# A change to a kernel

A Trainium2 kernel in Tile. Each change is traced through the code before it is run; then its result is given, and at the end why.

## The inputs

From the reference program:

~~~python
D_MODEL = 1024
BATCH = 1
SEQ = 1024
DEPTH = 1
PLE_DIM = 256
NORM_EPS = 1e-6
S5_WIDTH = 512
S5_GROUP = 16
S5_GROUPS = S5_WIDTH // S5_GROUP
S5_STATE = 64
S5_DT_MIN = 1e-3
S5_DT_MAX = 1e-1
LRU_WIDTH = 1280
LRU_HEADS = 10
LRU_HEAD_DIM = LRU_WIDTH // LRU_HEADS
LRU_C = 8.0
CONV_WIDTH = 4
IN_SPLITS = (
    S5_WIDTH,
    2 * S5_WIDTH,
    2 * S5_WIDTH + LRU_WIDTH,
    2 * S5_WIDTH + 2 * LRU_WIDTH,
    2 * S5_WIDTH + 2 * LRU_WIDTH + D_MODEL,
)
IN_COLS = 2 * S5_WIDTH + 2 * LRU_WIDTH + 2 * D_MODEL
kernel_name = 'hybrid_s5_rglru_gated_parallel'
~~~

The reference program's inputs, by name, type and shape:

~~~text
x: float32 [1, 1024, 1024]
p: float32 [1, 1, 1024, 256]
g_pre: float32 [1, 1024]
w_in: float32 [1, 1024, 5632]
s5_a_re: float32 [1, 32, 64]
s5_a_im: float32 [1, 32, 64]
s5_log_dt: float32 [1, 32]
s5_b_re: float32 [1, 32, 64, 16]
s5_b_im: float32 [1, 32, 64, 16]
s5_c_re: float32 [1, 32, 16, 64]
s5_c_im: float32 [1, 32, 16, 64]
s5_d: float32 [1, 512]
w_glu: float32 [1, 512, 1024]
w_bs: float32 [1, 512, 1024]
conv_w: float32 [1, 4, 1280]
conv_b: float32 [1, 1280]
lru_w_a: float32 [1, 10, 128, 128]
lru_b_a: float32 [1, 1280]
lru_w_x: float32 [1, 10, 128, 128]
lru_b_x: float32 [1, 1280]
lru_lambda: float32 [1, 1280]
w_bl: float32 [1, 1280, 1024]
w_out: float32 [1, 1024, 1024]
g_post: float32 [1, 1024]
w_ple: float32 [1, 256, 1024]
w_ple_gate: float32 [1, 1024, 1024]
~~~

## The kernel

This version passes the check below. Parts that the changes do not touch are left out, as marked.

~~~python
import math
from contextlib import ExitStack
import concourse.bass as bass
import concourse.tile as tile
from concourse import mybir
from concourse._compat import with_exitstack
from concourse.masks import make_identity
F32 = mybir.dt.float32
F32R = mybir.dt.float32r
I32 = mybir.dt.int32
AF = mybir.ActivationFunctionType
ALU = mybir.AluOpType
PSUM = bass.MemoryType.PSUM
DRAM = bass.MemoryType.DRAM
P = 128
NT = 1024
HT = 512
ND = 8
NS = 4
NL = 10
# ... lines 21 to 26 left out
CPAR = (("g_pre", 8), ("g_post", 8), ("lam", 10), ("b_a", 10), ("b_x", 10), ("conv_b", 10), ("conv_w", 40))
SPAR = (("a_re", 48), ("a_im", 48), ("log_dt", 48), ("d_skip", 32), ("b", 1024), ("c", 1024))
PARTS = ("A11", "S2", "A12", "S3", "S1", "A22", "S4")
def weight_plan():
    blocks, quads = [], []
    def chunk(names):
        first = len(blocks)
        blocks.extend(names)
        return (first, len(names))
    def cut(c):
        for o in range(0, c[1], 4):
            quads.append(("plain", c, o, min(4, c[1] - o)))
    def col(name, m, ks):
        return [(name, k, m) for k in ks]
    def plain(names):
        for o in range(0, len(names), 8):
            cut(chunk(names[o:o + 8]))
    def pairs(name, rows, nk, parts=PARTS):
        h = nk // 2
        lo, hi = range(h), range(h, nk)
        c0 = chunk([b for ks in (lo, hi) for r in rows for b in col(name, r[0], ks)])
        c1 = chunk([b for ks in (lo, hi) for r in rows for b in col(name, r[1], ks)])
        for part in parts:
            quads.append((part, c0, c1, 4))
    for m in range(0, ND, 2):
        plain(col("w_ple", m, range(2)) + col("w_ple", m + 1, range(2)))
    for m in range(0, NS, 2):
        for ks in (range(4), range(4, ND)):
            plain(col("w_in", m, ks) + col("w_in", m + 1, ks))
    for m in (*range(36, 44), *range(28, 36), 4, 5):
        plain(col("w_in", m, range(ND)))
    def gated(m, head):
        c = chunk(col("w_in", m, range(ND)))
        quads.append(("plain", c, 0, 4))
        if head >= 0:
            plain([("w_a", head, 0), ("w_x", head, 0)])
        quads.append(("plain", c, 4, 4))
    for m in range(NL):
        gated(8 + m, m - 1)
        plain(col("w_in", 18 + m, range(ND)))
    gated(6, NL - 1)
# ... lines 68 to 75 stand in the diff
        elif d > 1:
            for ks in (range(0, 8), range(8, 10)):
                plain(col("w_bl", d, ks))
    for d in range(0, ND, 4):
        pairs("w_bs", [(d, d + 1), (d + 2, d + 3)], NS)
    def outs(m, ks):
        cut(chunk(col("w_out", m, ks) + col("w_out", m + 2, ks)))
    lo, hi = range(4), range(4, 8)
    for m, ks in ((0, lo), (4, lo), (0, hi)):
        outs(m, ks)
    for m in range(0, ND, 2):
        c0, c1 = (chunk(col("w_out", m + i, range(ND))) for i in range(2))
        quads.extend((part, c0, c1, 4) for part in ("O2", "S3", "S1", "O4" if m else "S4"))
    for m, ks in ((1, hi), (5, hi), (4, hi)):
        outs(m, ks)
    cs = [chunk(col("w_ple_gate", m, range(ND))) for m in range(ND)]
    for h in range(2):
        if not h:
            for ks in (lo, hi):
                cut(chunk(col("w_ple_gate", 0, ks) + col("w_ple_gate", 1, ks)))
# ... lines 96 to 100 left out
def chunk_users():
    last, begun = {}, {}
    for i, q in enumerate(QUADS):
        for c in q[1:2] if q[0] == "plain" else q[1:3]:
            if q[0] in FIRST or q[0] == "plain" and q[2] == 0:
# ... lines 106 to 109 left out
class Weights:
    RING = 6
    RAW = 4
    def __init__(self, ctx, tc, src):
        self.nc = tc.nc
        self.src = src
        self.rawp = ctx.enter_context(tc.tile_pool(name="wraw", bufs=self.RAW))
        self.tmp = ctx.enter_context(tc.tile_pool(name="wtmp", bufs=1))
        self.ring = ctx.enter_context(tc.tile_pool(name="wring", bufs=self.RING))
        self.raws = {}
        self.live = [[], []]
# ... lines 121 to 123 left out
        self.done = []
# ... lines 125 to 129 left out
            t = self.tmp.tile([P, 2 * P], F32, tag="rawg", name=f"wraw{self.loads}")
        else:
            t = self.rawp.tile([P, 8 * P], F32, tag="raw", name=f"wraw{self.loads}")
# ... lines 133 to 147 left out
    def sum(self, upto):
        G = self.nc.gpsimd
        while len(self.ready) <= min(upto, len(QUADS) - 1):
# ... lines 151 to 162 left out
            if q[0] == "plain":
                _, c, o, n = q
# ... lines 165 to 178 left out
    def make(self, upto):
        nc = self.nc
        while len(self.done) <= min(upto, len(QUADS) - 1):
            i = len(self.done)
            self.sum(i)
            src, n = self.ready[i]
            t = self.ring.tile([P, 2, 4, P], F32R, tag="q", name=f"wq{i}")
            hi = t[:, 0].rearrange("p b m -> p (b m)")[:, :n * P]
            lo = t[:, 1].rearrange("p b m -> p (b m)")[:, :n * P]
            nc.scalar.activation(hi, src, AF.Copy)
            self.owed.append((i, lo, src, hi))
            self.done.append(t)
    def lows(self, upto):
        while self.owed and self.owed[0][0] <= upto:
            _, lo, src, hi = self.owed.pop(0)
            self.nc.vector.tensor_tensor(lo, src, hi.bitcast(F32), ALU.subtract)
    def next(self):
        self.make(self.pos)
        self.lows(self.pos)
        t = self.done[self.pos]
        n = QUADS[self.pos][3]
        self.pos += 1
        return [(t[:, 0, b, :], t[:, 1, b, :]) for b in range(n)]
    def ahead(self, held=1):
        n = self.pos + self.RING - 1 - held
        self.make(n)
        self.lows(n - 1)
        self.fetch(n + 8)
        self.sum(n + 2)
# ... lines 208 to 217 left out
):
    nc = tc.nc
    V, S, G, T = nc.vector, nc.scalar, nc.gpsimd, nc.tensor
    const = ctx.enter_context(tc.tile_pool(name="const", bufs=1))
    dram = ctx.enter_context(tc.tile_pool(name="dram", bufs=1, space=DRAM))
    px = ctx.enter_context(tc.tile_pool(name="px", bufs=2, space=PSUM))
    wide_ctx = ExitStack()
    pw2 = wide_ctx.enter_context(tc.tile_pool(name="pw2", bufs=3, space=PSUM))
    W = Weights(ctx, tc, w)
    pages = ctx.enter_context(tc.tile_pool(name="pages", bufs=1))
    page_pool = {i: pages for i in range(14)}
    def page(i, name, dt=F32R):
        return page_pool[i].tile([P, 2 * NT], dt, tag=f"pg{i}", name=name)
    ple_d = dram.tile([ND, P, NT], F32, name="ple_d")
    sgl_d = dram.tile([ND, P, NT], F32, name="sgl_d")
    sgs_d = dram.tile([ND, P, NT], F32, name="sgs_d")
    sil_d = dram.tile([NS, P, NT], F32, name="sil_d")
    ms_d = dram.tile([ND, P, NT], F32, name="ms_d")
    yl_d = dram.tile([P, NT], F32, name="yl_d")
    u_d = dram.tile([NS, 8, 16, 8, P], F32, name="u_d")
    y_d = dram.tile([NS, 8, 16, 8, P], F32, name="y_d")
# ... lines 239 to 243 left out
    ones = cst([P, P], "ones", 1.0)
# ... lines 245 to 255 left out
    gpre, gpost, conv_w, conv_b, b_a, b_x = (
        cp[n] for n in ("g_pre", "g_post", "conv_w", "conv_b", "b_a", "b_x"))
    HALF = [slice(0, HT), slice(HT, NT)]
    def split(hi, lo, src, eng=None):
        S.activation(hi, src, AF.Copy)
        (eng or V).tensor_tensor(lo, src, hi.bitcast(F32), ALU.subtract)
    def three(ps, wb, xb, start, stop, more=False):
        (wh, wl), (xh, xl) = wb, xb
        T.matmul(ps, wh, xh, start=start, stop=False, skip_group_check=more)
        T.matmul(ps, wh, xl, start=False, stop=False, skip_group_check=more)
        T.matmul(ps, wl, xh, start=False, stop=stop, skip_group_check=more)
    def bank(name):
        return pp.tile([P, HT], F32, tag="pp", name=name)
    def wide(name):
        return pw2.tile([P, NT], F32, tag="pw2", name=name)
    bg = []
    def tick():
        for g in list(bg):
            if next(g, bg) is bg:
                bg.remove(g)
    def drain():
        while bg:
            tick()
    def plain(nk, rhs, name, halves=(0, 1), wblocks=None):
        ps = {h: bank(f"ps_{name}_{h}") for h in halves}
        k = 0
        while k < nk:
            if wblocks is None:
                W.ahead()
            for wb in (wblocks or W.next()):
                for h in halves:
                    three(ps[h], wb, rhs(k, h), k == 0, k == nk - 1)
                k += 1
            if wblocks is None:
                tick()
        return ps
    def two(nk, rhs, name, pre=lambda k: None, ps=None):
        if ps is None:
            ps = [[bank(f"ps_{name}{t}_{h}") for h in range(2)] for t in range(2)]
        for k0 in range(0, nk, 4):
            wb = W.next()
            if k0 + 4 <= nk:
                wb += W.next()
            n = len(wb) // 2
            for k in range(k0, k0 + n):
                pre(k)
                if k % 2 == 0:
                    W.ahead(2)
                for t in range(2):
                    for h in range(2):
# ... lines 306 to 322 stand in the diff
        def run(op, banks, start):
            W.ahead()
            q = W.next()
            for i in rng:
                for k in range(kh):
                    three(banks[i], q[i * kh + k], ops[op](k), start and k == 0, k == kh - 1, not start)
            tick()
        def banks(n):
            return [bank(f"{name}{n}{i}") for i in rng]
        xs = banks("X")
        run("B11", xs, True)
        for i in rng:
            S.activation(u2[i], xs[i], AF.Copy)
        post()
        ys = banks("Y")
        run("T2", ys, True)
        for i in rng:
            V.tensor_tensor(u2[i], u2[i], ys[i], ALU.add)
        post()
        run("B21", xs, False)
        for i in rng:
            done(i, "11", xs[i])
        post()
        mid = [("T3", banks("Z"), "21", "T4"), ("T1", banks("W"), "12", "B22")]
        c22 = [dest(i, "22") for i in rng]
        for n, (op, bs, _, _) in enumerate(mid):
            run(op, bs, True)
            for i in rng:
                V.tensor_tensor(c22[i], c22[i] if n else u2[i], bs[i], ALU.add)
                if n:
                    done(i, "22", c22[i])
            post()
        for n, (_, bs, which, op) in enumerate(mid):
            run(op, bs, False)
            for i in rng:
                c = dest(i, which)
                c = u2[i] if n and c is None else c
                V.tensor_tensor(c, u2[i], bs[i], ALU.add)
                done(i, which, c)
            post()
    def build_ops(q, ops, lo_eng):
        q11, q12, q21, q22 = q
        split(*ops["B11"], q11, lo_eng())
        split(*ops["B22"], q22, lo_eng())
        yield
        V.tensor_tensor(q11, q12, q11, ALU.subtract)
        V.tensor_tensor(q12, q22, q12, ALU.subtract)
        V.tensor_tensor(q22, q22, q11, ALU.subtract)
        split(*ops["T2"], q22, lo_eng())
        yield
        split(*ops["B21"], q21, lo_eng())
        V.tensor_tensor(q21, q21, q22, ALU.subtract)
        split(*ops["T3"], q12, lo_eng())
        yield
# ... lines 377 to 387 stand in the diff
        V.tensor_scalar(var, ps[:, :nch], 1.0 / (ND * P), EPS, ALU.mult, ALU.add)
        S.activation(sd, var, AF.Sqrt)
        V.reciprocal(r, sd)
        V.tensor_tensor(t, r, r, ALU.mult)
        V.tensor_tensor(t, t, var, ALU.mult)
        V.tensor_scalar(t, t, -0.5, 1.5, ALU.mult, ALU.add)
        V.tensor_tensor(r, r, t, ALU.mult)
        diag = diag.rearrange("p (c t) -> p c t", c=nch)
        for h in range(n // HT):
            pb = px.tile([P, HT], F32, tag="px", name=f"psb_{name}_{h}")
            for c in range(4):
                cc = 4 * h + c
                V.tensor_scalar(diag[:, cc, :], ident, r[:, cc:cc + 1], None, ALU.mult)
            yield
            for c in range(4):
                cc = 4 * h + c
                T.matmul(pb[:, c * P:(c + 1) * P], ones, diag[:, cc, :], start=True, stop=True)
            res.append(pb)
        yield
    def pexp(take, src, n):
        x0, kf, q, e, m1 = (take(n) for _ in range(5))
# ... lines 409 to 413 left out
        V.tensor_scalar(kf, kf, MAGIC, None, ALU.subtract)
# ... lines 415 to 429 left out
        V.tensor_scalar(q, sc, 0.5, None, ALU.subtract)
# ... lines 431 to 444 left out
    def quarter(t):
        return t.rearrange("p (k n) -> p k n", n=HT)
# ... lines 447 to 450 left out
    prob = pctx.enter_context(tc.tile_pool(name="prob", bufs=1))
    pro = pctx.enter_context(tc.tile_pool(name="pro", bufs=1))
    x_half = [pool.tile([P, 4, NT], F32, name=f"xt{i}") for i, pool in enumerate((pro, prob))]
    def xt(k, s=slice(0, NT)):
        return x_half[k // 4][:, k % 4, s]
    def two_rows(i, name, dt=F32):
        return page(i, name, dt).rearrange("p (k n) -> p k n", k=2)
    sdp = two_rows(9, "sdp")
    ssq = sdp[:, 0]
# ... lines 460 to 462 left out
    scratch = page(8, "scratch", F32)
    NPAR = sum(n for _, n in SPAR)
    NPT = NPAR - 2048
    pt = scratch[:, :NPT]
    braw = page(7, "braw", F32)
    ET = mybir.EngineType
    ctx.enter_context(tc.manual_schedule(engines={ET.PE, ET.DVE, ET.Activation, ET.Pool}))
# ... lines 470 to 481 left out
    def load_x(ks):
        for k in ks:
            nc.sync.dma_start(xt(k), x[k * P:(k + 1) * P, :])
    W.fetch(0)
    for k in range(2):
        for h in range(2):
            nc.sync.dma_start(pf[:, k, HALF[h]], p[k * P:(k + 1) * P, HALF[h]])
    nc.sync.dma_start(cp_t, cpar)
    nc.sync.dma_start(pt, spar[:, :NPT])
    W.fetch(1)
    load_x(range(0, 3))
    W.fetch(2)
    load_x(range(3, 6))
# ... lines 495 to 506 stand in the diff
    pw_r, pw_i = pw[:, 0], pw[:, 1]
    bb_1, bb_2 = g32(bb[:, 0]), g32(bb[:, 1])
    S.activation(d_skip, pt[:16, NPT - 32:], AF.Copy)
    def s5_params():
        used = [NPT]
        def take(n):
            used[0] += n
            assert used[0] <= 2 * NT
            return scratch[:, used[0] - n:used[0]]
# ... lines 516 to 523 left out
        ex1, _ = yield from pexp(take, ex_in, 58)
# ... lines 525 to 573 left out
        S.activation(sn, ph, AF.Sin, scale=0.5)
        S.activation(cs, ph, AF.Sin, scale=-0.5, bias=halfpi)
# ... lines 576 to 616 left out
        G.tensor_tensor(zi, zi, tz, ALU.subtract)
        G.tensor_tensor(zi, zi, den, ALU.mult)
        def wide(t, sign):
            if sign:
                s_ = take(32)
                G.tensor_tensor(s_, t, sgn.to_broadcast([P, 32]), ALU.mult)
                t = s_
            return t.unsqueeze(2).to_broadcast([P, 32, 16])
        b1, b2, bt = (g32(braw[:, 512 * j:512 * j + 512]) for j in range(3))
        yield
        zrb, zis = wide(zr, False), wide(zi, True)
        G.tensor_tensor(bb_1, b1, zrb, ALU.mult)
        G.tensor_tensor(bt, b2, zis, ALU.mult)
        G.tensor_tensor(bb_1, bb_1, bt, ALU.subtract)
        yield
        zib, zrs = wide(zi, False), wide(zr, True)
# ... lines 633 to 637 left out
    def prep_steps(n):
        for _ in range(n):
            next(prep, None)
    def prep_exp(n):
        for _ in range(n):
            if not seen:
                seen.extend(["exp"] * (next(prep) == "exp"))
    def prep_until(mark):
        while next(prep, mark) != mark:
            pass
# ... lines 648 to 666 stand in the diff
        if m == 7:
            prep_exp(100)
            next(stats)
        ps = wide(f"ps_ple{m}")
        for k in range(2):
# ... lines 672 to 685 stand in the diff
        pass
    hq = {n: [quarter(page(i0 + j, f"h{n}{j}")) for j in range(2)]
          for n, i0 in (("B11", 0), ("B21", 4), ("B12", 10), ("B22", 12))}
    def hplain(k, h):
        hi, lo = hq[f"B{1 + k // 4}{1 + h}"]
        return hi[:, k % 4, :], lo[:, k % 4, :]
    def h_hi(k):
        for h in range(2):
            xs = xt(k, HALF[h])
            V.scalar_tensor_tensor(xs, xs, gpre[:, k:k + 1], rb[h], ALU.mult, ALU.mult)
            S.activation(hplain(k, h)[0], xs, AF.Copy)
    def h_build(k):
        if k == 0:
            h_hi(0)
        elif 0 < k < ND - 1:
# ... lines 701 to 707 stand in the diff
            prep_until("den")
    def u_out(m, ps, tile):
        for h in range(2):
            up = tile(h).rearrange("p (j k) -> p j k", j=8)
            S.activation(up.rearrange("p j k -> p k j"), ps[h].rearrange("p (k j) -> p k j", j=8), AF.Copy)
            nc.sync.dma_start(
                u_d[m].rearrange("g c j k -> (g c) j k")[:, :, 64 * h:64 * h + 64], up)
    ups = quarter(page(9, "ups", F32))
    def pair_of(name):
        return [[t[:, HALF[h]] for h in range(2)] for t in (wide(f"ps_{name}{i}") for i in range(2))]
    for t, ps in enumerate(two(ND, hplain, "u0", h_build, pair_of("u0"))):
        u_out(t, ps, lambda h: ups[:, 2 * t + h, :])
    def prep_rest():
        for _ in range(2):
# ... lines 722 to 724 left out
        for _ in prep:
            pass
    bg.append(prep_rest())
    u2, u3 = two(ND, hplain, "u2", ps=pair_of("u2"))
    u_out(2, u2, lambda h: pro.tile([P, HT], F32, tag=f"up{h}", name=f"up{h}"))
    drain()
    pctx.close()
    ev = s5x.enter_context(tc.tile_pool(name="ev", bufs=2))
    wk = s5x.enter_context(tc.tile_pool(name="wk", bufs=1))
# ... lines 734 to 739 left out
    def s5_table(hb):
        i0 = 2 * hb
        tt = wk.tile([P, 2, 2, P], F32, tag="tt", name=f"tt{hb}", bufs=2)
# ... lines 743 to 746 left out
        for m in range(7):
# ... lines 748 to 751 left out
            dst = tt[:, :, :, n:2 * n]
# ... lines 753 to 771 left out
    def s5_main(hb, table, before):
        b, i0, g0 = hb // 2, 2 * hb, 4 * (hb % 2)
# ... lines 774 to 795 left out
        ps = px.tile([P, HT], F32, tag="px", name=f"pwin{hb}")
# ... lines 797 to 802 left out
        ps = px.tile([P, HT], F32, tag="px", name=f"pkt{hb}")
# ... lines 804 to 811 left out
        pin = px.tile([P, 2, 2, P], F32, tag="px", name=f"pin{hb}")
# ... lines 813 to 817 left out
        for g2 in range(2):
            for r in range(2):
                S.activation(pq[64 * g2:64 * g2 + 64, r], pin[64 * r:64 * r + 64, :, g2, :], AF.Copy)
# ... lines 821 to 826 left out
        V.tensor_tensor(q[:, 1], ta[:, 1], tb[:, 0], ALU.subtract)
# ... lines 828 to 833 left out
        next(table, None)
# ... lines 835 to 839 left out
        for g2 in range(2):
            s = slice(64 * g2, 64 * g2 + 64)
            V.tensor_tensor(q[:64, :, g2, 1:], ta[s, 0, :, :e], tb[s, 1, :, :e], ALU.subtract)
            V.tensor_tensor(q[64:, :, g2, 1:], ta[s, 1, :, :e], tb[s, 0, :, :e], ALU.add)
        next(table, None)
        yield
        def finish():
            for _ in table:
                pass
            ysb = wk.tile([P, 4, P], F32, tag="ysb", name=f"ysb{hb}")
            ps = px.tile([P, HT], F32, tag="px", name=f"py{hb}")
            for g in range(4):
                o_ = ps[:, g * P:(g + 1) * P]
                T.matmul(o_, toep[:, g, :], U[:, g, :], start=True, stop=False)
                T.matmul(o_, ca[:, g, 1:9, :].rearrange("p d c -> p (d c)"), q[:, g // 2, g % 2, :],
                         start=False, stop=True)
            S.activation(ysb.rearrange("p g k -> p (g k)"), ps, AF.Gelu_apprx_tanh)
            nc.sync.dma_start(y_d[b][:, :, g0:g0 + 4].rearrange("j c g k -> (j c) g k"), ysb)
        return finish
    def s5_all():
        yield from s5_table(0)
        s5_out_weights(0)
        before = lambda: None
        for hb in range(8):
# ... lines 864 to 871 stand in the diff
            V.tensor_tensor(t, t, ps, ALU.mult)
        nc.sync.dma_start(dst, t)
    def ev_tile(name):
        return ev.tile([P, NT], F32, tag="c", name=name)
    def u_last():
        up = ev_tile("up3")
        u_out(3, u3, lambda h: up[:, HALF[h]])
        yield
    bg.append(u_last())
    bg.append(s5_all())
    for m in range(ND):
        light(36 + m, sgl_d[m], False, ev_tile)
    for m in range(ND):
        light(28 + m, sgs_d[m], False, ev_tile)
    for m in range(2):
        light(4 + m, sil_d[m], True, ev_tile)
    drain()
    s5x.close()
    lctx = ExitStack()
    l1 = lctx.enter_context(tc.tile_pool(name="l1", bufs=1))
    yl_home = {m: i for m, i in enumerate((2, 3, 6, 7, 8, 9, 4, 5, 10, 11))}
    yl, yl_raw = {}, {}
    def yl_page(m):
        t = page(yl_home[m], f"yl{m}", F32).rearrange("p (s n) -> p s n", s=2)
        yl[m] = t.bitcast(F32R)
        return t
    def lru_head(m):
        w_ = [conv_w[:, 4 * m + j:4 * m + j + 1] for j in range(4)]
        c = l1.tile([P, NT], F32, tag="c", name=f"c{m}", bufs=2)
        g = l1.tile([P, NT], F32, tag="g", name=f"g{m}", bufs=2)
        r, i, ta, sq = (l1.tile([P, NT], F32, tag=n, name=f"{n}{m}") for n in ("r", "i", "ta", "sq"))
        chl = l1.tile([P, 2, NT], F32R, tag="chl", name=f"chl{m}")
        def conv(ps):
            S.activation(c, ps, AF.Identity, scale=w_[3], bias=conv_b[:, m:m + 1])
            for d in (1, 2, 3):
                V.scalar_tensor_tensor(c[:, d:], ps[:, :NT - d], w_[3 - d], c[:, d:], ALU.mult, ALU.add)
        def early():
            yield
            for h in range(2):
                split(chl[:, 0, HALF[h]], chl[:, 1, HALF[h]], c[:, HALF[h]])
# ... lines 912 to 925 stand in the diff
            yield
            S.activation(r, r, AF.Exp, scale=nsp8[:, m:m + 1])
            S.activation(sq, r, AF.Square)
            yield
            V.scalar_tensor_tensor(ta, sq, 1.0, ta, ALU.add, ALU.mult)
            S.activation(ta, ta, AF.Sqrt)
            yield
            V.tensor_tensor(i, i, ta, ALU.mult)
            V.tensor_tensor_scan(sq, r, i, 0.0, ALU.mult, ALU.add)
            yield
            t = l1.tile([P, NT], F32, tag=f"yr{m}", name=f"yr{m}") if m in (6, 7) else g
            V.tensor_tensor(t, sq, g, ALU.mult)
            yl_raw[m] = t
            if m == NL - 1:
                nc.sync.dma_start(yl_d, t)
            if m < 6:
                yl_page(m)
                S.activation(yl[m][:, 0], t, AF.Copy)
# ... lines 944 to 953 stand in the diff
    def op_pages(names, idx):
# ... lines 955 to 969 stand in the diff
    for m in range(6, NL):
        t = yl_page(m)
        if m % 2:
            V.tensor_copy(yl[m][:, 0], yl_raw[m])
        else:
# ... lines 975 to 1032 stand in the diff
        nc.sync.dma_start(t[:, 1], yl_d)
        yield
        V.tensor_copy(yl[NL - 1][:, 0], t[:, 1])
        V.tensor_tensor(yl[NL - 1][:, 1], t[:, 1], t[:, 0], ALU.subtract)
        for kk in range(2):
            yield from build_ops([ysf[a // 2][:, kk, HALF[a % 2]] for a in range(4)],
                                 {n: [v[:, s, kk, :] for s in range(2)] for n, v in yt.items()}, lambda: V)
    bg.append(ys_build())
# ... lines 1041 to 1046 stand in the diff
        return lambda s, k: t[s][k // 4][:, k % 4, :]
    mg = {q: quarter(page(i, f"mg{q}", F32)) for q, i in ((11, 3), (21, 4), (12, 5), (22, 6))}
    mop = {}
    def op(name, i):
        mop[name] = [quarter(page(i + s, f"m{name}{s}")) for s in range(2)]
    def lagged(lo, src, hi, eng=None, copy=False):
        if copy:
            V.tensor_copy(hi, src)
        else:
            S.activation(hi, src, AF.Copy)
        late.append((eng or V, lo, src, hi))
        flush(1)
    def flush(n=0):
        while len(late) > n:
            eng, lo, src, hi = late.pop(0)
            eng.tensor_tensor(lo, src, hi.bitcast(F32), ALU.subtract)
# ... lines 1063 to 1066 left out
    gsp = [quarter(page(i, f"gsp{i}", F32)) for i in (0, 11)]
    mlp = quarter(page(1, "mlp", F32))
    ftp = quarter(page(2, "ftp", F32))
    slot = [0, 0]
    todo, late, mls = [], [], []
    def prefetch():
        while len(mls) < min(len(todo), 3):
            _, _, row, h = todo[len(mls)]
            slot[1] += 1
            ml = mlp[:, slot[1] % 4, :]
            nc.sync.dma_start(ml, ms_d[row][:, HALF[h]])
            mls.append(ml)
    def merge(n):
        for _ in range(min(n, len(todo))):
# ... lines 1081 to 1090 left out
    for d in range(0, ND, 4):
        def dest(i, which, d=d):
            return None if which == "12" else ftp[:, 2 * int(which[1]) - 2 + i, :]
        def done(i, which, v, d=d):
            row, h = d + 2 * i + int(which[0]) - 1, int(which[1]) - 1
            n = slot[0] = slot[0] + 1
            g = gsp[n // 4 % 2][:, n % 4, :]
            nc.sync.dma_start(g, sgs_d[row][:, HALF[h]])
            if which == "11":
                V.tensor_tensor(g, g, v, ALU.mult)
# ... lines 1101 to 1107 stand in the diff
        return x1p[k // 2][:, k % 2, HALF[h]]
    def out_ops():
        merge(len(todo))
        yield
        tmp = quarter(page(1, "mtmp", F32))
        op("T2", 12)
        op("T3", 14)
        for k in range(4):
            q11, q12, q22 = (mg[q][:, k, :] for q in (11, 12, 22))
            V.tensor_tensor(q11, q12, q11, ALU.subtract)
            G.tensor_tensor(q12, q22, q12, ALU.subtract)
            V.tensor_tensor(tmp[:, k, :], q22, q11, ALU.subtract)
# ... lines 1120 to 1130 left out
        for k in range(4):
            t4 = mg[21][:, k, :]
            V.tensor_tensor(t4, t4, tmp[:, k, :], ALU.subtract)
            yield
    def last_op():
        op("T4", 12)
        for k in range(4):
            op_split("T4", k, mg[21][:, k, :])
            if k % 2:
                yield
        flush()
        for i in (3, 4, 5, 6):
            x1p.append(page(i, f"x1{i}", F32).rearrange("p (k n) -> p k n", k=2))
        for k in range(ND):
# ... lines 1145 to 1152 stand in the diff
            mix[h][row // 4] = quarter(page(((0, 2), (18, 11))[h][row // 4], f"mix{h}{row // 4}", F32))
        return mix[h][row // 4][:, row % 4, :]
    def square(h, src):
        n = counts[h]
        counts[h] += 1
        if n == 0:
            S.activation(ssq[h], src, AF.Square)
        else:
            add_square(h)
            S.activation(sq[n % 2], src, AF.Square)
            pending[h].append(sq[n % 2])
    def add_square(h):
        for t in pending[h]:
            V.tensor_tensor(ssq[h], ssq[h], t, ALU.add)
        pending[h].clear()
    def product(ps, name, start):
        W.ahead()
        hi, lo = mop[name]
        for k, wb in enumerate(W.next()):
            three(ps, wb, (hi[:, k, :], lo[:, k, :]), start and k == 0, k == 3, not start)
        tick()
    xs = [bank(f"oX{p}") for p in range(4)]
    for p_ in range(4):
        product(xs[p_], "B11", True)
        S.activation(mixt(2 * p_, 1), xs[p_], AF.Copy)
        if p_ > 1:
            S.activation(mixt(2 * p_, 0), xs[p_], AF.Copy)
    for p_ in range(2):
        product(xs[p_], "B21", False)
        S.activation(mixt(2 * p_, 0), xs[p_], AF.Copy)
        square(0, xs[p_])
    add_square(0)
    for p_ in range(4):
        u, c21, c22 = mixt(2 * p_, 1), mixt(2 * p_ + 1, 0), mixt(2 * p_ + 1, 1)
        ps = bank(f"oY{p_}")
        product(ps, "T2", True)
        V.tensor_tensor(u, u, ps, ALU.add)
        if p_ == 3:
            bg.append(last_op())
        ps = bank(f"oZ{p_}")
        product(ps, "T3", True)
        V.tensor_tensor(c21, u, ps, ALU.add)
        ps = bank(f"oW{p_}")
# ... lines 1196 to 1198 left out
        square(1, c22)
        ps = bank(f"oV{p_}")
        product(ps, "B22", True)
        V.tensor_tensor(u, u, ps, ALU.add)
        square(1, u)
    drain()
    x1hl = {}
    squares = [[], []]
    def post_half(h):
        out_ = []
        while squares[h]:
# ... lines 1210 to 1216 stand in the diff
        next(st)
        yield
        for _ in st:
            pass
        rb = out_[0]
        x1hl[h] = hl = quads8(mpg[h], f"x1hl{h}")
        for k in range(ND):
            mk = mixt(k, h)
            V.tensor_tensor(mk, mk, rb, ALU.mult)
            V.scalar_tensor_tensor(x1(k, h), mk, gpost[:, k:k + 1], x1(k, h), ALU.mult, ALU.add)
            lagged(hl(1, k), x1(k, h), hl(0, k), G if k in (1, 3, 4, 5) else V)
            if k == ND - 1:
                flush()
            yield
    def gate_half(h, hl):
        def rhs(k, _):
            return hl(0, k), hl(1, k)
        first = {}
        if h:
            for n in range(4):
# ... lines 1237 to 1239 left out
                W.ahead()
                for b, wb in enumerate(W.next()):
                    three(first[m], wb, rhs(4 * q + b, h), q + b == 0, q * b == 3)
                tick()
        for m in range(ND):
            pl = plp[:, m % 4, :]
            nc.sync.dma_start(pl, ple_d[m][:, HALF[h]])
            sb = sbp[:, m % 4, :]
            def finish(ps, cs):
                S.activation(sb[:, cs], ps, AF.Sigmoid)
                V.tensor_tensor(sb[:, cs], sb[:, cs], pl[:, cs], ALU.mult)
                V.tensor_tensor(sb[:, cs], sb[:, cs], x1(m, h)[:, cs], ALU.add)
                nc.sync.dma_start(out[m * P:(m + 1) * P, h * HT + cs.start:h * HT + cs.stop], sb[:, cs])
            if h or m < ND - 1:
                finish(first.get(m) or plain(ND, rhs, f"pg{h}{m}", (h,))[h], slice(0, HT))
                continue
            W.ahead()
            wq = [W.next(), W.next()]
            for c in range(2):
                cs = slice(c * HT // 2, (c + 1) * HT // 2)
                ps = bank(f"ps_pgz{c}")[:, :HT // 2]
# ... lines 1261 to 1263 left out
    dg = quarter(page(1, "diags", F32))
    bg.append(post_half(1))
    for name, row in (("T4", 1), ("T4", 3), ("T4", 5), ("T4", 7), ("B21", 4), ("B21", 6)):
        c, ps = mixt(row, 0), bank(f"oV{row}")
# ... lines 1268 to 1276 left out
def kernel(**inputs):
# ... lines 1278 to 1291 left out
    def stacked(re, im):
        def rows(t):
            return t.transpose(1, 0, 2).reshape(64, 512)
# ... lines 1295 to 1320 left out
    aps = [
        nc.dram_tensor(n, t.shape, mybir.dt.from_np(t.dtype), kind="ExternalInput").ap()
        for n, t in arrays.items()
    ]
    aps.append(nc.dram_tensor("out_t", (NT, NT), F32, kind="ExternalOutput").ap())
# ... lines 1326 to 1329 left out
~~~

## The check

Each version is built for the chip and then run in the instruction-level simulator with its race detector on. The run must end, and the outputs must be finite and agree with the reference within bounds. A version can fail by a data race, a semaphore race, a deadlock, NaN or inf, wrong values, a read of memory that it has not written, or a refusal by the build. The simulator fills memory that was never written with NaN and refuses most reads of bytes that still belong to an earlier tile. Tile gives a tile its slot at its first write; tiles of one tag take their slots in the order in which the code first writes them, while other ready work may be reordered; a deadlock over slots is found when the kernel is built. The race detector takes semaphore waits and drains, with what follows from them, as order. Queue order serves between TensorE's matmuls and transposes, except in the row-tile case below; on another engine it does not order a compute instruction's write after an earlier compute instruction's read, whatever the distance. It also counts as data races, when nothing orders them, two engines on one PSUM bank and 32-partition quadrant, reads included; two matmuls from different row tiles of one tiling mode into one bank and quadrant; and two Pool instructions in which different Q7 cores both read or both write the same 16 partitions, the cores being counted from each operand's start partition. A wait on an engine's compute instruction covers its earlier compute instructions. Most reads of SBUF or PSUM bytes last written under another tensor's name are refused, padding included.

## Change 1, to the kernel above

~~~diff
--- before.py
+++ after.py
@@ -68,8 +68,8 @@
     plain(col("w_in", 7, range(ND)))
     for d in range(ND):
         if d == 3:
-            for js in ((0, 2), (1, 3)):
-                pairs("w_glu", [(4 + j, j) for j in js], NS)
+            for j in range(NS):
+                plain(col("w_glu", 4 + j, range(NS)) + col("w_glu", j, range(NS)))
         if d == 0:
             for ks in (range(0, 4), range(4, 8), range(8, 10)):
                 plain(col("w_bl", 0, ks) + col("w_bl", 1, ks))
@@ -306,17 +306,18 @@
                         three(ps[t][h], wb[t * n + k - k0], rhs(k, h), k == 0, k == nk - 1)
                 tick()
         return ps
-    def rows(rhs, name, between=lambda: None):
+    def rows(rhs, name, nk=ND, between=lambda q: False):
         ps = wide(f"ps_{name}")
-        for q in range(2):
-            W.ahead()
-            for b, wb in enumerate(W.next()):
+        k, held = 0, 1
+        while k < nk:
+            W.ahead(held)
+            for wb in W.next():
                 for h in range(2):
-                    three(ps[:, HALF[h]], wb, rhs(4 * q + b, h), q + b == 0, q * b == 3)
-                if b % 2:
+                    three(ps[:, HALF[h]], wb, rhs(k, h), k == 0, k == nk - 1)
+                k += 1
+                if k % 2 == 0:
                     tick()
-            if q == 0:
-                between()
+            held = 1 + bool(between(k // 4 - 1))
         return ps
     def strassen(ops, kh, npr, u2, name, dest, done, post=lambda: None):
         rng = range(npr)
@@ -377,11 +378,12 @@
         split(*ops["T1"], q11, lo_eng())
         split(*ops["T4"], q21, lo_eng())
         yield
-    def tok_rstd(v, ssq, n, name, res, diag):
+    def tok_rstd(v, ssqs, n, name, res, diag):
         nch = n // P
         ps = px.tile([P, HT], F32, tag="px", name=f"pst_{name}")
         for c in range(nch):
-            T.matmul(ps[:, c:c + 1], ssq[:, c * P:(c + 1) * P], ones[:, 0:1], start=True, stop=True)
+            for j, ssq in enumerate(ssqs):
+                T.matmul(ps[:, c:c + 1], ssq[:, c * P:(c + 1) * P], ones[:, 0:1], start=j == 0, stop=j == len(ssqs) - 1)
         yield
         v = v.rearrange("p (i n) -> p i n", i=4)
         var, r, t, sd = (v[:, i, :nch] for i in range(4))
@@ -495,12 +497,15 @@
     W.fetch(3)
     load_x(range(6, 8))
     nc.sync.dma_start(braw[:, :1024], spar[:, NPT:NPT + 1024])
+    def weights(upto):
+        W.make(upto)
+        W.lows(upto)
     S.activation(nsp8[:, 0:1], halfpi, AF.Sqrt)
-    W.make(0)
+    weights(0)
     for k in range(2):
         for h in range(2):
             split(p_hi[:, k, HALF[h]], p_lo[:, k, HALF[h]], pf[:, k, HALF[h]])
-    W.make(1)
+    weights(1)
     W.fetch(7)
     def g32(t):
         return t.rearrange("p (g c) -> p g c", g=32)
@@ -648,19 +653,15 @@
     prep_exp(24)
     def square(k):
         sq = sqs[k % 2][:, k // 2 % 2] if k else ssq
-        if k == 1:
-            G.tensor_tensor(sq, xt(k), xt(k), ALU.mult)
-        else:
-            S.activation(sq, xt(k), AF.Square)
-        if k:
-            for h in range(2) if k == ND - 1 else (slice(None),):
-                s = HALF[h] if k == ND - 1 else h
-                V.tensor_tensor(ssq[:, s], ssq[:, s], sq[:, s], ALU.add)
-                if k < 7:
-                    prep_exp(3)
+        S.activation(sq, xt(k), AF.Square)
+        if 0 < k < ND - 1:
+            V.tensor_tensor(ssq, ssq, sq, ALU.add)
+            prep_exp(5)
+        return sq
     rb = []
-    stats = tok_rstd(pro.tile([P, 4 * ND], F32, name="rs_pre"), ssq, NT, "pre", rb, sdp[:, 1])
-    squares = {0: (0,), 1: (1, 2), 2: (3,), 3: (4, 5), 4: (6, 7)}
+    ssqs = [ssq]
+    stats = tok_rstd(pro.tile([P, 4 * ND], F32, name="rs_pre"), ssqs, NT, "pre", rb, sdp[:, 1])
+    squares = {0: (0,), 1: (1, 2), 2: (3,), 3: (4,), 4: (5, 6), 5: (7,)}
     for m in range(ND):
         if m % 2 == 0:
             wb = W.next()
@@ -672,14 +673,16 @@
             for h in range(2):
                 three(ps[:, HALF[h]], wb[2 * (m % 2) + k], (p_hi[:, k, HALF[h]], p_lo[:, k, HALF[h]]), k == 0, k == 1)
         for k in squares.get(m, ()):
-            square(k)
+            sq = square(k)
+            if k == ND - 1:
+                ssqs.append(sq)
         if m == 7:
             next(stats)
         sb = ple_sb[m // 2][:, m % 2]
         S.activation(sb, ps, AF.Copy)
         nc.sync.dma_start(ple_d[m], sb)
-        if m in (2, 3, 5, 6):
-            W.make({2: 2, 3: 3, 5: 5, 6: 7}[m])
+        if m in (1, 3, 5, 6):
+            weights({1: 2, 3: 3, 5: 5, 6: 7}[m])
         if m == 3:
             W.fetch(11)
     for _ in stats:
@@ -701,7 +704,7 @@
             h_hi(k + 1)
         for h in range(2):
             hi, lo = hplain(k, h)
-            (G if k in ((4, 7), (0, 2, 3, 4))[h] else V).tensor_tensor(lo, xt(k, HALF[h]), hi.bitcast(F32), ALU.subtract)
+            (G if h else V).tensor_tensor(lo, xt(k, HALF[h]), hi.bitcast(F32), ALU.subtract)
         if k <= 0:
             h_hi(k + 1)
         if k == ND - 1:
@@ -864,8 +867,8 @@
             before = yield from s5_main(hb, s5_table(hb + 1) if hb < 7 else iter(()), before)
         yield
         before()
-    def light(wm, dst, silu, tile, between=lambda: None):
-        ps = rows(hplain, f"L{wm}", between)
+    def light(wm, dst, silu, tile, **kw):
+        ps = rows(hplain, f"L{wm}", **kw)
         t = tile(f"sg_{wm}")
         S.activation(t, ps, AF.Sigmoid)
         if silu:
@@ -912,14 +915,17 @@
         def gate(ps):
             S.activation(sq, ps, AF.Sigmoid)
             V.tensor_tensor(g, sq, ps, ALU.mult)
-        def gates():
-            wb = W.next()
-            for h in range(2):
-                for t, b, bias in ((r, wb[0], b_a), (i, wb[1], b_x)):
-                    ps = px.tile([P, HT], F32, tag="px", name=f"pg{m}{h}")
-                    three(ps, b, (chl[:, 0, HALF[h]], chl[:, 1, HALF[h]]), True, True)
-                    S.activation(t[:, HALF[h]], ps, AF.Sigmoid, bias=bias[:, m:m + 1])
-            bg.append(late())
+        held = []
+        def gates(h):
+            if h == 0:
+                held.extend(W.next())
+            for t, b, bias in ((r, held[0], b_a), (i, held[1], b_x)):
+                ps = px.tile([P, HT], F32, tag="px", name=f"pg{m}{h}")
+                three(ps, b, (chl[:, 0, HALF[h]], chl[:, 1, HALF[h]]), True, True)
+                S.activation(t[:, HALF[h]], ps, AF.Sigmoid, bias=bias[:, m:m + 1])
+            if h == 1:
+                bg.append(late())
+            return h == 0
         def late():
             S.activation(ta, r, AF.Tanh, scale=sp8[:, m:m + 1])
             V.tensor_tensor(i, i, c, ALU.mult)
@@ -944,10 +950,10 @@
                 yield
                 V.tensor_tensor(yl[m][:, 1], t, yl[m][:, 0].bitcast(F32), ALU.subtract)
         return conv, early, gate, gates
-    between = lambda: None
+    between = lambda q: False
     for m in range(NL):
         conv, early, gate, gates = lru_head(m)
-        conv(rows(hplain, f"rx{m}", between))
+        conv(rows(hplain, f"rx{m}", between=between))
         bg.append(early())
         gate(rows(hplain, f"rg{m}"))
         between = gates
@@ -955,15 +961,15 @@
         t = {n: page(i, f"{names}{n}").rearrange("p (s k n) -> p s k n", s=2, k=2)
              for n, i in zip(("B11", "T2", "B21", "T3", "T1", "T4", "B22"), idx)}
         return t, {n: (lambda k, v=v: (v[:, 0, k, :], v[:, 1, k, :])) for n, v in t.items()}
-    gops = {}
     gel = []
     def gel_load():
         for i in range(2):
-            gel.append(page(i, f"gel{i}", F32).rearrange("p (k j c) -> p k j c", k=2, j=8))
+            gel.append(page(i, f"gel{i}", F32).rearrange("p (b n) -> p b n", b=2))
         for b in range(NS):
+            v = gel[b // 2][:, b % 2].rearrange("p (j k) -> p j k", j=8)
             for g in range(8):
-                nc.sync.dma_start(gel[b // 2][16 * g:16 * g + 16, b % 2], y_d[b][:, :, g].rearrange("j c k -> c j k"))
-    light(6, sil_d[2], True, lambda name: l1.tile([P, NT], F32, tag="c", name=name, bufs=2), between)
+                nc.sync.dma_start(v[16 * g:16 * g + 16], y_d[b][:, :, g].rearrange("j c k -> c j k"))
+    light(6, sil_d[2], True, lambda name: l1.tile([P, NT], F32, tag="c", name=name, bufs=2), between=between)
     light(7, sil_d[3], True, lambda name: l1.tile([P, 2, NT], F32R, tag="chl", name=name).bitcast(F32)[:, 0])
     drain()
     gel_load()
@@ -975,58 +981,56 @@
             S.activation(yl[m][:, 0], yl_raw[m], AF.Copy)
         V.tensor_tensor(yl[m][:, 1], yl_raw[m], t[:, 0], ALU.subtract)
     lctx.close()
-    wide_ctx.close()
-    pp = ctx.enter_context(tc.tile_pool(name="pp", bufs=6, space=PSUM))
     rp = ctx.enter_context(tc.tile_pool(name="rp", bufs=1))
     page_pool.update({i: rp for i in (14, 15, 16, 17, 18)})
     h2 = ctx.enter_context(tc.tile_pool(name="h2", bufs=1))
+    geo = []
     def gel_build():
-        gt, gop = op_pages("ge", range(12, 19))
-        gops.update(gop)
-        gq = [gel[a // 2][:, :, :, 64 * (a % 2):64 * (a % 2) + 64].rearrange("p k j c -> p k c j")
-              for a in range(4)]
-        yield from build_ops(
-            gq, {n: [v[:, s].rearrange("p k (c j) -> p k c j", j=8) for s in range(2)] for n, v in gt.items()},
-            iter((G, G, V, V, G, V, V)).__next__)
+        for _ in range(5):
+            yield
+        for b in range(NS):
+            t = page(12 + b, f"geo{b}").rearrange("p (s n) -> p s n", s=2)
+            geo.append(t)
+            S.activation(t[:, 0], gel[b // 2][:, b % 2], AF.Copy)
+            yield
+            V.tensor_tensor(t[:, 1], gel[b // 2][:, b % 2], t[:, 0].bitcast(F32), ALU.subtract)
+            yield
     def ylr(k, h):
         return yl[k][:, 0, HALF[h]], yl[k][:, 1, HALF[h]]
     def bl(ds):
         gs = {}
         for d in ds:
-            for h in range(2):
-                gs[d, h] = h2.tile([P, HT], F32, tag=f"g{d % 2}{h}", name=f"blg{d}{h}")
-                nc.sync.dma_start(gs[d, h], sgl_d[d][:, HALF[h]])
-        ps = two(NL, ylr, "bl") if len(ds) > 1 else [plain(NL, ylr, f"bl{ds[0]}")]
-        for t, d in enumerate(ds):
-            for h in range(2):
-                V.tensor_tensor(gs[d, h], gs[d, h], ps[t][h], ALU.mult)
-                nc.sync.dma_start(ms_d[d][:, HALF[h]], gs[d, h])
+            gs[d] = h2.tile([P, NT], F32, tag=f"g{d % 2}", name=f"blg{d}")
+            nc.sync.dma_start(gs[d], sgl_d[d])
+        if len(ds) > 1:
+            ps = [wide(f"ps_bl{d}") for d in ds]
+            two(NL, ylr, "bl", ps=[[t[:, HALF[h]] for h in range(2)] for t in ps])
+        else:
+            ps = [rows(ylr, f"bl{ds[0]}", nk=NL)]
+        for t, d in zip(ps, ds):
+            V.tensor_tensor(gs[d], gs[d], t, ALU.mult)
+            nc.sync.dma_start(ms_d[d], gs[d])
     bg.append(gel_build())
     bl((0, 1))
     bl((2,))
     drain()
     ysf = [page(i, f"ysf{i}", F32).rearrange("p (k n) -> p k n", k=2) for i in range(2)]
-    for js, kk in (((0, 2), 0), ((1, 3), 1)):
-        for i in range(2):
-            nc.sync.dma_start(ysf[i][:, kk, :], sil_d[js[i]])
-    et = quarter(page(11, "et", F32))
-    ec = [h2.tile([P, HT], F32, tag=f"g0{i}", name=f"ec{i}") for i in range(2)]
-    def glu(kk):
-        def dest(i, which):
-            return {"12": None, "22": ec[i], "21": et[:, 2 + i, :]}[which]
-        def done(i, which, v):
-            y = ysf[i][:, kk, HALF[int(which[1]) - 1]]
-            if which[0] == "1":
-                t = et[:, 2 + i, :]
-                S.activation(t, v, AF.Sigmoid)
-                V.tensor_tensor(y, y, t, ALU.mult)
-            if which == "21":
-                V.tensor_tensor(y, y, v, ALU.mult)
-            elif which == "12":
-                V.tensor_tensor(y, y, ec[i], ALU.mult)
-        strassen(gops, 2, 2, [et[:, i, :] for i in range(2)], f"E{kk}", dest, done)
-    glu(0)
-    glu(1)
+    def ysr(j):
+        return ysf[j // 2][:, j % 2]
+    for j in range(NS):
+        nc.sync.dma_start(ysr(j), sil_d[j])
+    et = page(11, "et", F32).rearrange("p (i n) -> p i n", i=2)
+    def ger(k, h):
+        return geo[k][:, 0, HALF[h]], geo[k][:, 1, HALF[h]]
+    def by_slot(t):
+        return t.rearrange("p (k j) -> p j k", j=8)
+    for j in range(NS):
+        t, y = et[:, j % 2], ysr(j)
+        pb = rows(ger, f"eb{j}", nk=NS)
+        S.activation(by_slot(t), pb.rearrange("p (j k) -> p j k", j=8), AF.Sigmoid)
+        V.tensor_tensor(t, t, y, ALU.mult)
+        pa = rows(ger, f"ea{j}", nk=NS)
+        V.tensor_tensor(by_slot(y), by_slot(t), pa.rearrange("p (j k) -> p j k", j=8), ALU.mult)
     yt, yop = op_pages("ys", range(12, 19))
     def ys_build():
         t = yl_page(NL - 1)
@@ -1041,6 +1045,8 @@
     for d in range(3, ND):
         bl((d,))
     drain()
+    wide_ctx.close()
+    pp = ctx.enter_context(tc.tile_pool(name="pp", bufs=6, space=PSUM))
     mpg = ((7, 8, 12, 13), (14, 15, 16, 17))
     def quads8(idx, name):
         t = [[quarter(page(idx[2 * s + q], f"{name}{s}{q}")) for q in range(2)] for s in range(2)]
@@ -1101,7 +1107,8 @@
                 v = None
             todo.append((g, v, row, h))
             prefetch()
-        u2 = [h2.tile([P, HT], F32, tag=f"g{d // 4}{i}", name=f"Fu{i}{d}") for i in range(2)]
+        ut = h2.tile([P, NT], F32, tag=f"g{d // 4}", name=f"Fu{d}")
+        u2 = [ut[:, HALF[i]] for i in range(2)]
         strassen(yop, 2, 2, u2, f"F{d}", dest, done, post=lambda: merge(1 + len(todo) // 4))
     x1p = []
     def x1(k, h):
@@ -1145,8 +1152,8 @@
             nc.sync.dma_start(x1p[k // 2][:, k % 2], x[k * P:(k + 1) * P, :])
     bg.append(out_ops())
     mix = {1: [None] * 2, 0: [None] * 2}
-    sq = [h2.tile([P, HT], F32, tag=f"g{i}0", name=f"sq{i}") for i in range(2)]
-    ssq = [h2.tile([P, HT], F32, tag=f"g{i}1", name=f"ssq{i}") for i in range(2)]
+    sq, ssq = ([t[:, HALF[i]] for i in range(2)] for t in (
+        h2.tile([P, NT], F32, tag=f"g{j}", name=n) for j, n in enumerate(("sq", "ssq"))))
     counts, pending = [0, 0], [[], []]
     def mixt(row, h):
         if mix[h][row // 4] is None:
@@ -1210,7 +1217,7 @@
             square(h, squares[h].pop(0))
             yield
         add_square(h)
-        st = tok_rstd(dg[:, 2, 32 * h:32 * h + 32], ssq[h], HT, f"post{h}", out_, dg[:, h, :])
+        st = tok_rstd(dg[:, 2, 32 * h:32 * h + 32], [ssq[h]], HT, f"post{h}", out_, dg[:, h, :])
         if h == 0:
             yield
         next(st)
~~~

### Trace

1. The diff, hunk by hunk.
- `weight_plan`: w_glu changes from two `pairs` groups to four plain chunks of 8 blocks.
- `rows`: takes `nk`; `between(q)` is called after every quad; `W.ahead(held)`; ticks fall at even k.
- `tok_rstd`: takes a list `ssqs` and accumulates into PSUM columns, tag px.
- Prologue: `weights(upto)` joins make and lows; the make moves from m 2 to m 1.
- `square`: all on ScalarE; square 7 is not added, but appended to `ssqs`.
- `h_build`: the subtract engine depends on h alone.
- `light`: passes keywords on.
- `gates(h)`: two halves, and `late()` is appended only at h == 1. Tiles r, i, ta, sq, chl (one slot each).
- Conv loop and `light(6)`: `between=` keyword.
- `gel`, `geo`: pages 12 to 15; GLU now runs through `rows` into pw2.
- `bl`: wide PSUM and h2 tags g0, g1 of [P, NT]; `wide_ctx.close()` and pp come later.
- `Fu`, `sq`, `ssq` of the output part become halves of the wide h2 tiles.

2. Do the w_glu quads match what is consumed? `plain` makes one chunk of 8 blocks per j, cut at o = 0 and 4: quad w_glu 4+j, then quad w_glu j. `rows(ger, f"eb{j}", nk=NS)` takes one `W.next()` and `rows(ger, f"ea{j}", nk=NS)` the next. That is 8 quads planned and 8 taken, in the same order, ahead of w_bl 3.

3. Does `nk=NL` fit? For d = 2 the plan cuts `range(0, 8)` into 4 and 4 and `range(8, 10)` into 2. `rows` goes k = 4, 8, 10; stop falls at k == 9, start at k == 0. It ends exactly at 10.

4. Does the ring of 6 hold the gate quad across the second half? After k = 4, `between(0)` runs `held.extend(W.next())`, so the gate quad is pos-1. `gates` returns True, held = 2, and `W.ahead(2)` makes up to pos+3. Quad pos+3 takes the slot of pos-3, so pos-2 to pos+3 stay live. After the following `W.next()` the gate quad is pos-2 and nothing more is made before `gates(1)`. It survives.

5. `tok_rstd`: for each c, j = 0 starts and j = 1 stops before column c+1 starts. The next start clears bits of the bank, as the PSUM page of the Trainium skill says, but column c is already complete and its data stays. The list is read at the first `next(stats)` at m == 7, after square 7 was appended at m == 5. It covers all eight squares: `square` adds k = 1 to 6 into ssq, and k = 7 sits in `sqs[1][:, 1]`, last used before by k = 3, whose add has been issued and which Tile orders.

6. Now the LRU heads. Is the postponed `late()` still far enough along when its tiles are reused? Tiles: `r, i, ta, sq = (l1.tile([P, NT], F32, tag=n, ...)`, where l1 has `bufs=1` and no override, so sq0 and sq1 share one slot. The accesses of sq of head m are:
- `gate`: `S.activation(sq, ps, AF.Sigmoid)` and `V.tensor_tensor(g, sq, ps, ALU.mult)`;
- `late`: `S.activation(sq, r, AF.Square)`, `V.scalar_tensor_tensor(ta, sq, 1.0, ta, ALU.add, ALU.mult)`, the scan into sq, and `V.tensor_tensor(t, sq, g, ALU.mult)`.

7. Count the resumes of `late`. Resume 1: Tanh and i*c, then yield. Resume 2: Exp and Square. Resume 3: the ta product and Sqrt. Resume 4: `V.tensor_tensor(i, i, ta, ...)` and the scan. Resume 5: `V.tensor_tensor(t, sq, g, ...)`. The last use of sq is in resume 5.

8. In the old order, `between()` ran after q == 0 of rx{m+1}. The rest of rx gave 2 ticks (b = 1, 3) and rg{m+1} gave 4. The sum is 6, so resume 5 was issued inside rg{m+1}, before `gate` of head m+1.

9. In the new order, take m = 0. In rx1, k = 2 and k = 4 tick, and `between(0)` runs half 0. At k = 6 and 8 the ticks pass with no late0 in bg. Then `between(1)` runs `gates(1)`, which does `bg.append(late())`. The generator has not started. conv(1) is issued, and early(1) is appended. rg1 ticks at k = 2, 4, 6, 8. `tick` advances each generator once by `next(g, bg)`, so late0 gets resumes 1 to 4 and stops after the scan.

10. Next comes `gate(rows(hplain, "rg1"))`. It issues `S.activation(sq, ps, AF.Sigmoid)` on sq1, the first write of that tile, which must obtain the sole slot. sq0 is still to be read by resume 5, issued at the first tick of rx2. Could that read overtake? `tc.manual_schedule(engines={ET.PE, ET.DVE, ET.Activation, ET.Pool})` keeps these engines in written order. On VectorE, `V.tensor_tensor(g, sq, ps)` of head 1 stands before late0's `V.tensor_tensor(t, sq, g)`. The former waits for ScalarE's write of sq1, that write waits for the slot of sq0, and the slot waits for the latter. The cycle closes.

11. Does any extra tick stand between? `conv`, `gates` and `W.ahead` have none in the printed lines, and `drain()` comes only after `light(7)`. The lines left out of `W.ahead`'s helpers belong to weights and hold no view of bg in their printed parts. The same count holds for every middle head. For m = 8, `gates(1)` falls in rx9 and gate(9) follows after four resumes. Head 9's late has no successor taking sq.

12. Other slots of the group: chl1 is first written in early(1), after gates(1) of head 0 read chl0. r1 and i1 are first written at `gates(0)` in rx2 after two ticks, when late0 has had 6 resumes. c and g have two slots. Only sq is overrun.

13. Remaining places.
- h2: g0 and g1 of [P, NT] take the bytes of the four former half tiles.
- pw2's 3 wide tiles (6 banks) plus px's 2 fill the 8 banks. pp's 6 enter only after `wide_ctx.close()`, and nothing printed between uses `bank`: `bl` hands its own ps to `two`.
- GLU: `geo` has 5 idle resumes, then two per b, and it is finished by `drain()` at the latest, before `ger`. The j-major layout of gel is undone by `by_slot` on both the sigmoid and the product, so time index 8k+j agrees with sil.

14. Weighing: the quad counts, ring, statistics and GLU layout close. The one fault is the slot of tag sq, reached on the first head pair and certain on the fixed queue order. The build should find this cycle before any simulation. The forecast is a deadlock over slots.

Verdict before the run: it deadlocks (chance of passing: 4 in 100).

### Result

The version deadlocked.

~~~text
DeadlockException: Deadlock detected!
Tile gel0_4569 (needed by I-4571, InstDMACopy from kernel.py::971) is waiting for a slot of tag 'pg0' of pool 'pages' (bufs=1); all of that tag's slots are held by hB110_442.
Tile gel1_4570 (needed by I-4587, InstDMACopy from kernel.py::971) is waiting for a slot of tag 'pg1' of pool 'pages' (bufs=1); all of that tag's slots are held by hB111_443.
Tile wraw38_3170 (needed by I-3171, InstDMACopy from kernel.py::134) is waiting for a slot of tag 'rawg' of pool 'wtmp' (bufs=1); all of that tag's slots are held by wraw35_3002.
Tile wraw39_3172 (needed by I-3173, InstDMACopy from kernel.py::134) is waiting for a slot of tag 'raw' of pool 'wraw' (bufs=4); all of that tag's slots are held by wraw33_2848, wraw34_2881, wraw36_3004, wraw37_3041.
Tile sq1_2914 (needed by I-3071, InstActivation from kernel.py::916) is waiting for a slot of tag 'sq' of pool 'l1' (bufs=1); all of that tag's slots are held by sq0_2781.
Tile pg11_3149 (needed by I-3150, InstMatmult from kernel.py::264) is waiting for a slot of tag 'px' of pool 'px' (bufs=2); all of that tag's slots are held by pg10_3112, pg10_3117.
If the tiles on a line above must be live at the same time, raise bufs= for their tag or give some of them another tag.
  line 1333, in kernel: with tile.TileContext(nc) as tc:
~~~

## Trying a fix

Step 10 found this fault: sq1_2914 waits for tag 'sq' of pool 'l1' (bufs=1), held by sq0_2781. pg11_3149 and likely wraw38_3170 and wraw39_3172 queue behind it, as do gel0_4569 and gel1_4570. The repair keeps `gate` off sq, using g's existing two slots without extra space.

~~~diff
--- before.py
+++ after.py
@@ -914,6 +914,6 @@
                 split(chl[:, 0, HALF[h]], chl[:, 1, HALF[h]], c[:, HALF[h]])
         def gate(ps):
-            S.activation(sq, ps, AF.Sigmoid)
-            V.tensor_tensor(g, sq, ps, ALU.mult)
+            S.activation(g, ps, AF.Sigmoid)
+            V.tensor_tensor(g, g, ps, ALU.mult)
         held = []
         def gates(h):
~~~

Tile sq is now first written in resume 2 of `late`, inside rg of the next head; the previous head read its sq for the last time at the first tick of the preceding rx. Tile g of head m takes the slot of head m-2, whose printed reads are issued by then. No bytes are added. The in-place product keeps its values. A second fault in the new GLU or PSUM layout remains possible, but none shows in the printed lines. Chance of passing: 86 in 100.

The patched version passed the check.

The run confirms that taking sq out of `gate` ends the deadlock; it does not test each hunk alone, and the patched version was not run on a chip. The patch cures the fault and keeps the whole change. `gate`'s sigmoid now waits on g's slot from two heads back. "inside rg of the next head" fails for head 9, whose `late` runs from `light(7)` on. No other printed place needs mending.

## Why change 1 failed

A tile of a single-slot tag gets its slot only when the last use of the tile before it (here a read) is done, and on an engine held to written order that use must not stand behind work that needs the new tile. The first half is the settled rule on slots, the second follows from `manual_schedule` in the code. Before the change the six ticks between `between()` and the next `gate` kept the reader in front; no declared order did.

On a chip. The build stops while the instructions are being ordered, so no program exists and nothing reaches a chip.

The trace in hindsight. The forecast was right, and steps 6 to 10 decided it. The recount agrees: the last read of sq in the fifth segment of `late()`, four ticks of rg1, six ticks in the old order. Step 1 puts `gel` on pages 12 to 15, which is false: `gel_load` takes pages 0 and 1, and only `geo` lies on pages 12 to 15. The forecast does not rest on it.

Step 11 rested partly on left-out lines of the `W.ahead` helpers, and the deadlock bears out its count. The patched version keeps all of change 1 and alters only two lines of `gate` that the change had not touched, so its pass supports steps 2 to 5, 12 and 13 on the quads, the ring, `ssqs`, the h2 tiles and the GLU layout taken together.

To carry over. Where a change starts a background generator later in a loop, count the ticks left before the next iteration first writes each single-slot tag, against the segment that holds the old tile's last read. With engines held to written order, one tick short is a slot deadlock if that last read then stands, on its engine, behind work that waits for the new tile.
